# A change to a kernel

A Trainium2 kernel in Tile. Each change is traced through the code before it is run; then its result is given, and at the end why.

## The inputs

From the reference program:

~~~python
D_MODEL = 1024
BATCH = 1
SEQ = 512
DEPTH = 1
D_PLE = 256
M_HEADS = 4
M_QK = 128
M_V = 256
M_WIDTH = M_HEADS * M_V
M_CHUNK = 64
CONV_W = 4
A_HEADS = 8
A_DH = 64
A_WIDTH = A_HEADS * A_DH
IDX_HEADS = 8
IDX_DH = 64
TOPK_MAX = 256
Q_BLOCK = 128
REL_BUCKETS = 32
REL_MAX_DIST = 128
D_MIX = M_WIDTH + A_WIDTH
EPS = 1e-6
PROJ_SIZES = [
    M_HEADS * M_QK,
    M_HEADS * M_QK,
    M_WIDTH,
    M_WIDTH,
    M_WIDTH,
    2 * M_HEADS,
    A_WIDTH,
    A_WIDTH,
    A_WIDTH,
    A_WIDTH,
    IDX_HEADS * IDX_DH,
    IDX_DH,
    IDX_HEADS,
]
PROJ_TOTAL = int(sum(PROJ_SIZES))
SPLIT_POINTS = [int(v) for v in np.cumsum(PROJ_SIZES)[:-1]]
kernel_name = "hybrid_mlstm_dsa_parallel_heads"
_drawn_inputs = setup_inputs
def setup_inputs(seed: int = 0) -> dict:
    key = jax.random.key(seed)
    ks = jax.random.split(key, 16)
    f32 = jnp.float32
    x = jax.random.normal(ks[0], (BATCH, SEQ, D_MODEL), f32)
    p = jax.random.normal(ks[1], (DEPTH, BATCH, SEQ, D_PLE), f32)
    w_in = jax.random.normal(ks[2], (DEPTH, D_MODEL, PROJ_TOTAL), f32) * D_MODEL ** -0.5
    i_bias = 0.1 * jax.random.normal(ks[3], (DEPTH, M_HEADS), f32)
    f_bias = jnp.linspace(3.0, 6.0, M_HEADS, dtype=f32)[None] + 0.1 * jax.random.normal(ks[4], (DEPTH, M_HEADS), f32)
    b_gate = jnp.concatenate([i_bias, f_bias], axis=-1)
    conv_w = jax.random.normal(ks[5], (DEPTH, CONV_W, 2 * M_HEADS * M_QK), f32) * CONV_W ** -0.5
    w_out = jax.random.normal(ks[6], (DEPTH, D_MIX, D_MODEL), f32) * D_MIX ** -0.5
    norm_in = 1.0 + 0.1 * jax.random.normal(ks[7], (DEPTH, D_MODEL), f32)
    m_norm = 1.0 + 0.1 * jax.random.normal(ks[8], (DEPTH, M_WIDTH), f32)
    rel_bias = 0.5 * jax.random.normal(ks[9], (REL_BUCKETS, A_HEADS), f32)
    w_ple = jax.random.normal(ks[10], (DEPTH, D_PLE, D_MODEL), f32) * D_PLE ** -0.5
    w_ple_gate = jax.random.normal(ks[11], (DEPTH, D_MODEL, D_MODEL), f32) * D_MODEL ** -0.5
    norm_final = 1.0 + 0.1 * jax.random.normal(ks[12], (D_MODEL,), f32)
    return {"x": x, "p": p, "w_in": w_in, "b_gate": b_gate, "conv_w": conv_w, "w_out": w_out,
            "norm_in": norm_in, "m_norm": m_norm, "rel_bias": rel_bias, "w_ple": w_ple,
            "w_ple_gate": w_ple_gate, "norm_final": norm_final}
def setup_inputs(seed=0):
    import zlib
    import numpy as np
    out = dict(_drawn_inputs(seed))
    spreads = {}
    factors = {}
    for name, (base, spread) in spreads.items():
        noise = np.random.default_rng([zlib.crc32(name.encode()), seed]).standard_normal(out[name].shape)
        drawn = base * np.exp(spread * noise) if base else spread * noise
        out[name] = __import__('jax').numpy.asarray(drawn.astype(out[name].dtype))
    for name, factor in factors.items():
        out[name] = (out[name] * factor).astype(out[name].dtype)
    return out
~~~

## The kernel

This version passes the check below.

~~~python
import heapq
import math
from contextlib import ExitStack
from itertools import chain
import numpy as np
import concourse.bass as bass
import concourse.tile as tile
from concourse import mybir
from concourse.masks import make_identity
from concourse._compat import with_exitstack
F32 = mybir.dt.float32
F32R = mybir.dt.float32r
AF = mybir.ActivationFunctionType
OP = mybir.AluOpType
PSUM = bass.MemoryType.PSUM
DRAM = bass.MemoryType.DRAM
P = 128
S = 512
D = 1024
NT = S // P
KT = D // P
MH, MQK, MV = 4, 128, 256
AH, DH = 8, 64
IH, IDH = 8, 64
TOPK = min(256, S // 4)
BUCKETS, MAXDIST = 32, 128
DPLE = 256
EPS = 1e-6
NTMP, NHM, NKEEP = 7, 3, 37
COST_SC, COST_CV, COST_TK, COST_MX, RATE_M, RATE_A = 1.2, 1.6, 2.0, 2.0, 3.5, 3.2
SPLITP = range(40, 62, 2)
NR, NW, NS = 3, 4, 1
QK0 = 10
POOLW = (0, 1, 2)
SW = 1664
BIG = 1e30
C_MQ, C_MK, C_MV, C_MO, C_MZ = 0, 512, 1024, 2048, 3072
C_IF = 4096
C_AQ, C_AK, C_AV, C_AZ = 4104, 4616, 5128, 5640
C_IQ, C_IK, C_IW = 6152, 6664, 6728
@with_exitstack
def block_kernel(ctx: ExitStack, tc: tile.TileContext, x, p, w_in, b_gate, conv_w, w_out, norm_in,
                 m_norm, rel_bias, w_ple, w_ple_gate, norm_final, buckets, out):
    nc = tc.nc
    V, A, G, T = nc.vector, nc.scalar, nc.gpsimd, nc.tensor
    def pool(name, bufs=1, space=None):
        kw = {} if space is None else {"space": space}
        return ctx.enter_context(tc.tile_pool(name=name, bufs=bufs, **kw))
    cp = pool("const")
    wp = pool("weights")
    sp = pool("slots")
    dp = pool("scratch", space=DRAM)
    pp = pool("psum", space=PSUM)
    def urgent():
        return tc.high_priority(offset=4000)
    def slot(tag, bufs, dtype=F32, shape=(P, S), name=None):
        return sp.tile(list(shape), dtype, tag=tag, bufs=bufs, name=name or tag)
    def tmp(name, dtype=F32, shape=(P, S)):
        return slot("t", NTMP, dtype, shape, name)
    def keep(name, dtype=F32, shape=(P, S)):
        return slot("L", NKEEP, dtype, shape, name)
    def mm_bank(name):
        return pp.tile([P, S], F32, tag="mm", bufs=4, name=name)
    def x_bank(name, shape=(P, S)):
        return pp.tile(list(shape), F32, tag="x", bufs=4, name=name)
    def col(name, n=1, bufs=1):
        return cp.tile([P, n], F32, tag=name, bufs=bufs, name=name)
    def f(ap):
        return ap.bitcast(F32)
    xs = [[keep(f"x{i}_{c}") for c in range(2)] for i in range(NT)]
    with urgent():
        for i in range(NT):
            for c in range(2):
                nc.sync.dma_start(xs[i][c], x[0, i * P:(i + 1) * P, c * S:(c + 1) * S])
    vrows = cp.tile([48, P], F32, name="vrows")
    with urgent():
        nc.gpsimd.dma_start(vrows[0:8, :], norm_in[0].rearrange("(k p) -> k p", p=P))
        nc.gpsimd.dma_start(vrows[8:16, :], m_norm[0].rearrange("(k p) -> k p", p=P))
        nc.gpsimd.dma_start(vrows[16:48, :], conv_w[0].rearrange("j (k p) -> (j k) p", p=P))
    ident = cp.tile([P, P], F32, name="ident")
    make_identity(nc, ident)
    neghalf = col("neghalf", 16)
    G.memset(neghalf, -0.5)
    vcols = cp.tile([P, 56], F32, name="vcols")
    def g_in(kt):
        return vcols[:, kt:kt + 1]
    def g_m4(c):
        return vcols[:, 48 + c:49 + c]
    def cw(j, c):
        return vcols[:, 16 + 8 * j + c:17 + 8 * j + c]
    uH = sp.tile([P, KT, S], F32R, tag="uH", bufs=1, name="uH")
    uL = sp.tile([P, KT, S], F32R, tag="uL", bufs=1, name="uL")
    ss = cp.tile([P, NT, 4], F32, name="ss")
    KP = 2
    plan, loaded, ready, count = [], {}, {}, [0, 0, 0]
    def slab(src, k0, nk, cols):
        plan.append(([src[k0 * P:(k0 + nk) * P, c:c + m] for c, m in cols], nk))
    def load(k):
        srcs, nk = plan[k]
        n = sum(src.shape[1] for src in srcs)
        raw = wp.tile([P, KP * S], F32, tag="raw", bufs=NR, name="raw")[:, 0:nk * n].rearrange("p (k n) -> p k n", n=n)
        o = 0
        for src in srcs:
            m = src.shape[1]
            nc.sync.dma_start(raw[:, :, o:o + m], src.rearrange("(k p) c -> p k c", p=P))
            o += m
        loaded[k] = raw
    def split(k):
        raw = loaded.pop(k)
        nk, n = raw.shape[1:]
        h = wp.tile([P, KP * S], F32R, tag="wh", bufs=NW, name="wh")[:, 0:nk * n].rearrange("p (k n) -> p k n", n=n)
        l = wp.tile([P, KP * S], F32R, tag="wl", bufs=NW, name="wl")[:, 0:nk * n].rearrange("p (k n) -> p k n", n=n)
        ready[k] = h, l
        halves = [slice(0, nk // 2), slice(nk // 2, nk)]
        jobs.extend((k, A.activation, (h[:, q, :], raw[:, q, :], AF.Copy)) for q in halves)
        E = G if k in SPLITP else V
        jobs.extend((k, E.tensor_tensor, (l[:, q, :], raw[:, q, :], f(h)[:, q, :], OP.subtract)) for q in halves)
    jobs = []
    def work():
        k, fn, args = jobs.pop(0)
        fn(*args)
        if (not jobs or jobs[0][0] != k) and count[0] < len(plan):
            load(count[0])
            count[0] += 1
    def feed(k):
        while count[1] < min(k + NS + 1, len(plan)):
            split(count[1])
            count[1] += 1
        while jobs and jobs[0][0] <= k:
            work()
    def piece():
        k = count[2]
        feed(k)
        count[2] += 1
        return ready.pop(k)
    back, credit, clock, due, pace = [], [0.0], [0], [], [1.0]
    def later(n, fn, *args):
        heapq.heappush(due, (clock[0] + n, len(order), fn, args))
        order.append(None)
    order = []
    def tick():
        clock[0] += 1
        while due and due[0][0] <= clock[0]:
            _, _, fn, args = heapq.heappop(due)
            fn(*args)
        if jobs:
            work()
        credit[0] += pace[0]
        while back and credit[0] >= 0.0:
            g = back[0]
            cost = next(g, None)
            if cost is None:
                back.remove(g)
            else:
                credit[0] -= cost
        if not back:
            credit[0] = 0.0
    def pair(b):
        return [(C_AQ + P * b, P), (C_AK + P * b, P)]
    for cols in ([(C_IQ, S)], [(C_MQ, S)], [(C_MK, S)], [(C_MV, S)], [(C_MV + S, S)], [(C_MO, S)], [(C_MZ, S)],
                 [(C_MO + S, S)], [(C_MZ + S, S)], pair(0), [(C_AV, S)], pair(1), pair(2), pair(3), [(C_AZ, S)]):
        nk = KP * S // sum(m for _, m in cols)
        for k0 in range(0, KT, nk):
            slab(w_in[0], k0, nk, cols)
    for c in range(2):
        for k0 in range(0, 12, KP):
            slab(w_out[0], k0, KP, [(c * S, S)])
    for c in range(2):
        slab(w_ple[0], 0, 2, [(c * S, S)])
        for k0 in range(0, KT, KP):
            slab(w_ple_gate[0], k0, KP, [(c * S, S)])
    def dense_fm(nb, evac, tok0=0, name="fm"):
        nt = S - tok0
        banks = [mm_bank(f"{name}{b}") for b in range(nb)]
        k0 = 0
        while k0 < KT:
            h, l = piece()
            nk = h.shape[1]
            for b in range(nb):
                bs = slice(b * P, (b + 1) * P)
                for k in range(nk):
                    kt = k0 + k
                    T.matmul(banks[b][:, 0:nt], h[:, k, bs], uH[:, kt, tok0:], start=(kt == 0), stop=False)
                    T.matmul(banks[b][:, 0:nt], h[:, k, bs], uL[:, kt, tok0:], start=False, stop=False)
                    T.matmul(banks[b][:, 0:nt], l[:, k, bs], uH[:, kt, tok0:], start=False, stop=(kt == KT - 1))
                    if kt == KT - 1:
                        evac(b, banks[b])
                    tick()
                    yield
            k0 += nk
    def dense_tm(aH, aL, kts, evac, name="tm", late=False):
        banks = [mm_bank(f"{name}{i}") for i in range(NT)]
        for k0 in range(0, len(kts), KP):
            sub = kts[k0:k0 + KP]
            h, l = piece()
            steps = [(i, k) for i in range(NT) for k in range(KP)]
            if late and k0 + KP >= len(kts):
                steps.sort(key=lambda t: t[1])
            for i, k in steps:
                kt = sub[k]
                first = k0 + k == 0
                last = k0 + k == len(kts) - 1
                T.matmul(banks[i], aH(kt, i), h[:, k, :], start=first, stop=False)
                T.matmul(banks[i], aH(kt, i), l[:, k, :], start=False, stop=False)
                T.matmul(banks[i], aL(kt, i), h[:, k, :], start=False, stop=last)
                if last:
                    evac(i, banks[i])
                tick()
                yield
    def run(*gens):
        for g in gens:
            for _ in g:
                pass
    def weave(main, fill, rate):
        due = 0.0
        for k, _ in enumerate(main):
            due += rate(k)
            while due >= 1.0:
                due -= 1.0
                next(fill, None)
        run(fill)
    def u_h(kt, i):
        return uH[:, kt, i * P:(i + 1) * P]
    def u_l(kt, i):
        return uL[:, kt, i * P:(i + 1) * P]
    gb = cp.tile([P, 2], F32, name="gb")
    G.memset(gb[:, 0:1], 0.0)
    G.memset(gb[:, 1:2], 1.0)
    G.memset(gb[64:72, 1:2], float(IH) ** -0.5)
    NM = 108
    wv = w_in[0].rearrange("(k p) c -> p k c", p=P)
    qi, iqp, iqw, xt = {}, {}, {}, {}
    def evac_iq(b, ps):
        n = S - P
        half = [slice(0, 64), slice(64, 128)]
        for s in range(2):
            t = qi[2 * b + s] = keep(f"qi{2 * b + s}", F32R, (P, n))
            A.activation(t[half[s], :], ps[half[s], 0:n], AF.Copy, scale=IDH ** -0.5)
        for s in range(2):
            t = qi[2 * b + s]
            V.scalar_tensor_tensor(t[half[1 - s], :], ps[half[s], 0:n], IDH ** -0.5, f(t[half[s], :]),
                                   op0=OP.mult, op1=OP.subtract)
    def iq_step(b, kt):
        h, l = iqw[kt // KP]
        k, bs, n = kt % KP, slice(b * P, (b + 1) * P), S - P
        if b not in iqp:
            iqp[b] = mm_bank(f"iq{b}")
        T.matmul(iqp[b][:, 0:n], h[:, k, bs], uH[:, kt, P:], start=(kt == 0), stop=False)
        T.matmul(iqp[b][:, 0:n], l[:, k, bs], uH[:, kt, P:], start=False, stop=False)
        T.matmul(iqp[b][:, 0:n], h[:, k, bs], uL[:, kt, P:], start=False, stop=(kt == KT - 1))
    def misc_step(kt):
        T.matmul(mps[0:NM, :], mh[:, kt, :], uH[:, kt, :], start=(kt == 0), stop=False)
        T.matmul(mps[0:NM, :], ml[:, kt, :], uH[:, kt, :], start=False, stop=False)
        T.matmul(mps[0:NM, :], mh[:, kt, :], uL[:, kt, :], start=False, stop=(kt == KT - 1))
    def turn(kt, i):
        T.transpose(xt[kt][:, i * P:(i + 1) * P], xs[i][kt // 4][:, (kt % 4) * P:(kt % 4 + 1) * P], ident)
    def spread(i):
        T.transpose(rps[:, i * P:(i + 1) * P], ss[:, i, 3:4].to_broadcast([P, P]), ident)
    def weights(kt):
        q, k = kt // KP, kt % KP
        if k == 0:
            iqw[q] = [wp.tile([P, KP, S], F32R, tag=t, bufs=NW, name=t) for t in ("wh", "wl")]
        h, l = iqw[q]
        A.activation(h[:, k, :], loaded[q][:, k, :], AF.Copy)
        (G if kt in POOLW else V).tensor_tensor(l[:, k, :], loaded[q][:, k, :], f(h)[:, k, :], OP.subtract)
    us = {}
    def scaled(kt):
        us[kt] = tmp("u")
        V.scalar_tensor_tensor(us[kt], xt[kt], g_in(kt), rB, op0=OP.mult, op1=OP.mult)
    def high(kt):
        A.activation(uH[:, kt, :], us[kt], AF.Copy)
    def low(kt):
        V.tensor_tensor(uL[:, kt, :], us.pop(kt), f(uH[:, kt, :]), OP.subtract)
    load(0)
    load(1)
    EN = mybir.EngineType
    with tc.manual_schedule(engines={EN.PE, EN.DVE, EN.Activation, EN.Pool}):
        for kt in range(4):
            xt[kt] = mm_bank(f"xt{kt}")
        vps = x_bank("vps")
        xt[4], xt[5] = x_bank("xt4"), x_bank("xt5")
        rps = x_bank("rps")
        for i in range(NT):
            if i == 3:
                T.transpose(vps[:, 0:48], vrows, ident[0:48, 0:48])
                V.tensor_copy(vcols[:, 0:48], vps[:, 0:48])
                V.tensor_scalar(vcols[:, 48:56], vcols[:, 8:16], 0.25, None, op0=OP.mult)
            for kt in range(4):
                turn(kt, i)
            for c in range(2):
                junk = tmp("junk")
                A.activation(junk, xs[i][c], AF.Square, scale=D ** -0.5, accum_out=ss[:, i, c:c + 1])
            V.scalar_tensor_tensor(ss[:, i, 2:3], ss[:, i, 0:1], EPS, ss[:, i, 1:2], op0=OP.add, op1=OP.add)
            G.tensor_tensor(ss[:, i, 3:4], ss[:, i, 2:3], neghalf[:, 0:1], OP.pow)
        for i in range(3):
            spread(i)
        weights(0)
        turn(4, 0)
        turn(4, 1)
        turn(4, 2)
        spread(3)
        turn(4, 3)
        for i in range(NT):
            turn(5, i)
        rB = tmp("rB")
        A.activation(rB, rps, AF.Copy)
        xt[6] = x_bank("xt6")
        for i in range(NT):
            turn(6, i)
        for kt in range(KT):
            if kt == 0:
                scaled(0)
                scaled(1)
            high(kt)
            low(kt)
            if kt < KT - 1:
                weights(kt + 1)
            if kt < KT - 2:
                scaled(kt + 2)
            if kt == 0:
                mraw = wp.tile([P, KT, 80], F32, tag="raw", bufs=NR, name="mraw")
                nc.sync.dma_start(mraw[:, :, 0:72], wv[:, :, C_IK:C_IK + 72])
                nc.sync.dma_start(mraw[:, :, 72:80], wv[:, :, C_IF:C_IF + 8])
                nc.sync.dma_start(gb[72:76, 0:1], b_gate[0, 0:4].rearrange("(h o) -> h o", o=1))
                nc.sync.dma_start(gb[104:108, 0:1], b_gate[0, 4:8].rearrange("(h o) -> h o", o=1))
                load(2)
                load(3)
            if kt == 3:
                mh = wp.tile([P, KT, NM], F32R, tag="wh", bufs=NW, name="mh")
                ml = wp.tile([P, KT, NM], F32R, tag="wl", bufs=NW, name="ml")
                G.memset(f(mh)[:, :, 76:104], 0.0)
                G.memset(f(ml)[:, :, 76:104], 0.0)
                for a, b, n in ((0, 0, 76), (104, 76, 4)):
                    A.activation(mh[:, :, a:a + n], mraw[:, :, b:b + n], AF.Copy)
                    G.tensor_tensor(ml[:, :, a:a + n], mraw[:, :, b:b + n], f(mh)[:, :, a:a + n], OP.subtract)
            if kt == 7:
                feed(5)
            for b in range(min(kt + 1, 4)):
                for k in range(kt if b < kt or kt >= 4 else 0, kt + 1):
                    iq_step(b, k)
            if kt == 2:
                xt[7] = x_bank("xt7")
                for i in range(NT):
                    turn(7, i)
            if kt == 5:
                mps = x_bank("mps")
                for k in range(6):
                    misc_step(k)
            if kt == 6:
                for q in range(4):
                    loaded.pop(q)
                for q in range(4, 4 + NR):
                    load(q)
                count[:] = [4 + NR, 4, 4]
        misc_step(6)
        misc_step(7)
    ctx.enter_context(tc.manual_schedule(engines={EN.PE, EN.DVE, EN.Activation, EN.Pool}))
    for b in range(4):
        evac_iq(b, iqp[b])
    k1 = keep("ik1", F32R)
    k2 = keep("ik2", F32R)
    rw = [keep(f"rows{r}") for r in range(4)]
    for o in (0, 64):
        A.activation(k1[o:o + 64, :], mps[0:64, :], AF.Copy)
    A.activation(rw[0][64:76, :], mps[64:76, :], AF.Identity, bias=gb[64:76, 0:1], scale=gb[64:76, 1:2])
    A.activation(rw[0][96:108, :], mps[96:108, :], AF.Identity, bias=gb[96:108, 0:1])
    for o in (0, 64):
        V.tensor_tensor(k2[o:o + 64, :], mps[0:64, :], f(k1[0:64, :]), OP.subtract)
    iwt = cp.tile([P, NT, 12], F32, name="iwt")
    rb = cp.tile([BUCKETS, AH], F32, name="rb")
    nc.sync.dma_start(rb, rel_bias)
    oh = tmp("oh", shape=(BUCKETS, S))
    nc.sync.dma_start(oh, buckets)
    tv = sp.tile([P, SW], F32, tag="sH", bufs=1, name="tv")[0:AH, 0:S]
    V.memset(tv[:, 256:S], BIG)
    tdram = dp.tile([AH, P, S], F32, name="tdram")
    def prepare():
        yield 10.0
        iw_ps = x_bank("iw_ps")
        for i in range(1, NT):
            T.transpose(iw_ps[:, i * 12:(i + 1) * 12], rw[0][64:76, i * P:(i + 1) * P], ident[64:76, 64:76])
        yield 1.0
        V.tensor_copy(iwt[:, 1:, :], iw_ps[:, 12:48].rearrange("p (i c) -> p i c", c=12))
        tv_ps = x_bank("tv_ps")
        T.matmul(tv_ps[0:AH, :], rb, oh, start=True, stop=True)
        yield 2.0
        V.tensor_copy(tv[:, 0:256], tv_ps[0:AH, 0:256])
        yield 2.0
        nc.scalar.dma_start(tdram[:, :, 0:384],
                            tv[:, 0:384].rearrange("h (o c) -> h o c", o=1).to_broadcast([AH, P, 384]))
    def load_bias():
        t = sp.tile([P, AH, 2 * P], F32, tag="tz", bufs=1, name="tz")
        nc.scalar.dma_start(t, bass.AP(tensor=tdram.tensor, offset=tdram.offset + P - 1,
                                     ap=[[S - 1, P], [P * S, AH], [1, 2 * P]]))
        return t
    mqk = {}
    def conv(c, raw):
        y = mqk[c]
        for j in range(1, 4):
            V.scalar_tensor_tensor(y[:, j:], raw[:, 0:S - j], cw(3 - j, c), y[:, j:], op0=OP.mult, op1=OP.add)
            yield COST_CV
        A.activation(raw, y, AF.Tanh, scale=0.5)
        yield COST_CV
        V.scalar_tensor_tensor(y, raw, 1.0, y, op0=OP.add, op1=OP.mult)
        yield 1.0
    def evac_qk(c0):
        def go(b, ps):
            c = c0 + b
            y = mqk[c] = keep(f"mqk{c}")
            raw = keep(f"raw{c}")
            A.activation(raw, ps, AF.Copy)
            A.activation(y, ps, AF.Copy, scale=cw(3, c))
            back.insert(len(back) - 1, conv(c, raw))
        return go
    fr = [r[96:108, :] for r in rw]
    lr = [r[64:76, :] for r in rw]
    ones = col("ones")
    G.memset(ones, 1.0)
    OFF = [0, 512, 896, 1152]
    adram = dp.tile([MH, 1280], F32, name="adram")
    def sequences():
        A.activation(fr[1], fr[0], AF.Abs)
        A.activation(fr[2], fr[1], AF.Exp, scale=-1.0)
        yield 3.0
        A.activation(fr[1], fr[2], AF.Ln, bias=1.0)
        yield 3.0
        V.scalar_tensor_tensor(lr[2], fr[0], 0.0, fr[1], op0=OP.min, op1=OP.subtract)
        yield 1.0
        V.tensor_tensor_scan(lr[1], lr[2], lr[0], 0.0, op0=OP.add, op1=OP.max)
        yield 2.0
        arow = sp.tile([P, SW], F32, tag="sL", bufs=1, name="arow")
        ar = arow[64:76]
        for j in range(NT):
            n = S - j * P
            seg = ar[:, OFF[j]:OFF[j] + n]
            V.tensor_tensor_scan(seg, ones[64:76, :].to_broadcast([12, n]), lr[2][:, j * P:], 0.0, op0=OP.mult, op1=OP.add)
            yield 1.0
            V.tensor_tensor(lr[3][:, j * P:(j + 1) * P], lr[0][:, j * P:(j + 1) * P], seg[:, 0:P], OP.subtract)
            V.tensor_tensor(seg, seg, lr[1][:, j * P:], OP.subtract)
            yield 1.0
        later(2, nc.scalar.dma_start, adram, arow[72:76, 0:1280])
    sel, ended = {}, [False]
    def scores():
        def summed(sc, r, i, h):
            w = iwt[:, i, h:h + 1]
            if h == 0:
                V.tensor_scalar(sc, r, w, None, op0=OP.mult)
            else:
                V.scalar_tensor_tensor(sc, r, w, sc, op0=OP.mult, op1=OP.add)
        def causal(sc, i):
            G.affine_select(out=sc[:, i * P:], in_=sc[:, i * P:], compare_op=OP.is_ge, fill=-1e38, base=0,
                            pattern=[[-1, P]], channel_multiplier=1)
        for i in range(1, NT):
            n = (i + 1) * P
            sc = sel[i] = keep(f"sc{i}", shape=(P, n))
            for h in range(IH):
                ps = x_bank("is_ps", (P, n))
                lhs = qi[h][:, (i - 1) * P:i * P]
                T.matmul(ps, lhs, k1[:, 0:n], start=True, stop=False)
                T.matmul(ps, lhs, k2[:, 0:n], start=False, stop=True)
                r = tmp("relu", shape=(P, n))
                later(1, A.activation, r, ps, AF.Relu)
                later(2, summed, sc, r, i, h)
                yield COST_SC
            later(4, causal, sc, i)
    def topk():
        for r in range(TOPK // 8):
            for i in range(1, NT):
                m8 = col(f"m8_{i}", 8, bufs=2)
                V.max(out=m8, in_=sel[i])
                yield COST_TK / 2
                V.match_replace(out=sel[i], in_to_replace=m8, in_values=sel[i], imm_value=-3e38)
                yield COST_TK / 2
        for i in range(1, NT):
            V.tensor_scalar(sel[i], sel[i], -2e38, BIG, op0=OP.is_gt, op1=OP.mult)
            yield 1.0
        ended[0] = True
    back += [prepare(), scores(), sequences(), topk()]
    run(dense_fm(4, evac_qk(0), name="mq"), dense_fm(4, evac_qk(4), name="mk"))
    vH, vL = {}, {}
    def evac_mv(c):
        def go(i, ps):
            for d, dd in ((0, vH), (1, vL)):
                dd[i, c] = keep(f"v{d}_{i}_{c}", F32R, (P, 2, MV + 2))
            src = ps.rearrange("p (h v) -> p h v", h=2)
            G.memset(f(vH[i, c])[:, :, MV:], 1.0)
            G.memset(f(vL[i, c])[:, :, MV:], 0.0)
            A.activation(vH[i, c][:, :, 0:MV], src, AF.Copy)
            later(1, V.tensor_tensor, vL[i, c][:, :, 0:MV], src, f(vH[i, c])[:, :, 0:MV], OP.subtract)
        return go
    for c in range(2):
        run(dense_tm(u_h, u_l, list(range(KT)), evac_mv(c), name="mv"))
    gcol = cp.tile([P, 2, NT, MH], F32, name="gcol")
    def gate_columns():
        gc_ps = x_bank("gc_ps")
        for q, r in ((0, 3), (1, 1)):
            for i in range(NT):
                o = (q * NT + i) * 12
                T.transpose(gc_ps[:, o:o + 12], lr[r][:, i * P:(i + 1) * P], ident[64:76, 64:76])
            yield 1.0
        yield 1.0
        gc = gc_ps[:, 0:96].rearrange("p (q i c) -> p q i c", q=2, c=12)
        V.tensor_copy(gcol[:, 0], gc[:, 0, :, 8:12])
        V.tensor_scalar(gcol[:, 1], gc[:, 1, :, 8:12], -43.0, None, op0=OP.max)
        yield 2.0
        A.activation(gcol[:, 1], gcol[:, 1], AF.Exp, scale=-2.0)
        yield 2.0
        V.tensor_scalar(gcol[:, 1], gcol[:, 1], EPS, None, op0=OP.mult)
    back.insert(0, gate_columns())
    go = {}
    def evac_o(b0):
        def ev(b, ps):
            go[b0 + b] = keep(f"go{b0 + b}")
            A.activation(go[b0 + b], ps, AF.Tanh, scale=0.5)
        return ev
    def evac_z(b0):
        def ev(b, ps):
            sz = tmp("sz")
            g = go[b0 + b]
            A.activation(sz, ps, AF.Tanh, scale=0.5)
            later(1, V.scalar_tensor_tensor, sz, sz, 1.0, ps, OP.add, OP.mult)
            later(2, V.scalar_tensor_tensor, g, g, 1.0, sz, OP.add, OP.mult)
        return ev
    def gates_oz(c):
        yield from dense_fm(4, evac_o(4 * c), name="o")
        yield from dense_fm(4, evac_z(4 * c), name="z")
    mixH, mixL = {}, {}
    def split_mix(h):
        for c in (2 * h, 2 * h + 1):
            mixH[c], mixL[c] = keep(f"mixH{c}", F32R), keep(f"mixL{c}", F32R)
            A.activation(mixH[c], go[c], AF.Copy)
            yield COST_MX
            V.tensor_tensor(mixL[c], go[c], f(mixH[c]), OP.subtract)
            yield COST_MX
    qkH, qkL = {}, {}
    def split_qk(h):
        for c in (h, 4 + h):
            y = mqk.pop(c)
            qkH[c], qkL[c] = keep(f"qkH{c}", F32R), keep(f"qkL{c}", F32R)
            A.activation(qkH[c], y, AF.Copy)
            later(2, V.tensor_tensor, qkL[c], y, f(qkH[c]), OP.subtract)
    ex, sHL = {}, {}
    def decays_load(h, j):
        n = S - j * P
        e = ex[h, j] = tmp("e", shape=(P, n))
        nc.scalar.dma_start(e, bass.AP(tensor=adram.tensor, offset=adram.offset + h * 1280 + OFF[j],
                                       ap=[[0, P], [1, n]]))
    def decays(h, j):
        e = ex[h, j]
        G.affine_select(out=e[:, 0:P], in_=e[:, 0:P], compare_op=OP.is_ge, fill=-BIG, base=0,
                        pattern=[[1, P]], channel_multiplier=-1)
        later(2, A.activation, e, e, AF.Exp, gcol[:, 0, j, h:h + 1])
    def state_scores(h, j):
        if j == 0:
            sHL[h] = [sp.tile([P, SW], F32R, tag=t, bufs=1, name=t) for t in ("sH", "sL")]
        sH, sL = sHL[h]
        n = S - j * P
        seg = slice(OFF[j], OFF[j] + n)
        e = ex.pop((h, j))
        ps = x_bank("st_ps", (P, n))
        js, ts = slice(j * P, (j + 1) * P), slice(j * P, S)
        T.matmul(ps, qkH[4 + h][:, js], qkH[h][:, ts], start=True, stop=False)
        T.matmul(ps, qkH[4 + h][:, js], qkL[h][:, ts], start=False, stop=False)
        T.matmul(ps, qkL[4 + h][:, js], qkH[h][:, ts], start=False, stop=True)
        later(1, V.scalar_tensor_tensor, e, ps, 0.25 * MQK ** -0.5, e, OP.mult, OP.mult)
        later(2, A.activation, sH[:, seg], e, AF.Copy)
        later(3, V.tensor_tensor, sL[:, seg], e, f(sH[:, seg]), OP.subtract)
    def numerators(h, i):
        sH, sL = sHL[h]
        c = h // 2
        ps = x_bank("nm_ps", (P, MV + 2))
        for j in range(i + 1):
            o = OFF[j] + (i - j) * P
            aH, aL = sH[:, o:o + P], sL[:, o:o + P]
            bH, bL = vH[j, c][:, h % 2, :], vL[j, c][:, h % 2, :]
            T.matmul(ps, aH, bH, start=(j == 0), stop=False)
            T.matmul(ps, aH, bL, start=False, stop=False)
            T.matmul(ps, aL, bH, start=False, stop=(j == i))
        st = col("st", 4, bufs=4)
        hm = sp.tile([P, MV], F32, tag="hm", bufs=NHM, name="hm")
        def squares():
            A.activation(st[:, 0:1], ps[:, MV:MV + 1], AF.Square, scale=EPS ** 0.5)
            A.activation(hm, ps[:, 0:MV], AF.Square, scale=MV ** -0.5, accum_out=st[:, 1:2])
        def factor():
            V.scalar_tensor_tensor(st[:, 2:3], st[:, 0:1], gcol[:, 1, i, h:h + 1], st[:, 1:2], op0=OP.max, op1=OP.add)
            G.tensor_tensor(st[:, 3:4], st[:, 2:3], neghalf[:, 0:1], OP.pow)
        def turned():
            hp = x_bank("hp_ps", (P, MV))
            for q in range(2):
                T.transpose(hp[:, q * P:(q + 1) * P], hm[:, q * P:(q + 1) * P], ident)
            later(1, gate, hp)
        def gate(hp):
            for q in range(2):
                g = go[2 * h + q][:, i * P:(i + 1) * P]
                V.scalar_tensor_tensor(g, hp[:, q * P:(q + 1) * P], g_m4(2 * h + q), g, op0=OP.mult, op1=OP.mult)
            if i == NT - 1:
                back.insert(0, split_mix(h))
        later(1, squares)
        later(2, factor)
        later(4, A.activation, hm, ps[:, 0:MV], AF.Copy, 0.0, st[:, 3:4])
        later(8, turned)
    def mlstm():
        steps = [(fn, h, k) for h in range(MH) for fn in (state_scores, numerators) for k in range(NT)]
        for k, (fn, h, i) in enumerate(steps):
            fn(h, i)
            for ahead, prep in ((1, decays), (2, decays_load)):
                if k + ahead < len(steps) and steps[k + ahead][0] is state_scores:
                    later(1, prep, *steps[k + ahead][1:])
            if fn is numerators and i == 0 and h < MH - 1:
                later(2, split_qk, h + 1)
            yield
    az = {}
    def evac_az(b, ps):
        az[b] = keep(f"az{b}")
        A.activation(az[b], ps, AF.Tanh, scale=0.5)
        later(1, V.scalar_tensor_tensor, az[b], az[b], 1.0, ps, OP.add, OP.mult)
    av = {}
    def evac_av(i, ps):
        t = av[i] = sp.tile([P, AH, 2 * DH], F32R, tag="av", bufs=NT, name=f"av{i}")
        src = ps.rearrange("p (h d) -> p h d", h=AH)
        A.activation(t[:, :, 0:DH], src, AF.Copy)
        later(1, V.tensor_tensor, t[:, :, DH:], src, f(t)[:, :, 0:DH], OP.subtract)
    aq, ak1, ak2 = {}, {}, {}
    def evac_aqk(pair):
        def go(b, ps):
            half = [slice(0, 64), slice(64, 128)]
            for s in range(2):
                h, me, other = 2 * pair + s, half[s], half[1 - s]
                if b == 0:
                    t = aq[h] = keep(f"aq{h}", F32R)
                    later(s, A.activation, t[me, :], ps[me, :], AF.Copy, 0.0, -DH ** -0.5)
                    later(s + 2, V.scalar_tensor_tensor, t[other, :], ps[me, :], -DH ** -0.5, f(t[me, :]),
                          OP.mult, OP.subtract)
                else:
                    t1, t2 = ak1[h], ak2[h] = keep(f"ak1_{h}", F32R), keep(f"ak2_{h}", F32R)
                    for q, o in enumerate((me, other)):
                        later(2 * s + q, A.activation, t1[o, :], ps[me, :], AF.Copy)
                        later(2 * s + q + 4, V.tensor_tensor, t2[o, :], ps[me, :], f(t1[me, :]), OP.subtract)
        return go
    def attention():
        units = [(h, i) for h in range(AH) for i in range(NT)]
        prob, pt, ha = {}, {}, {}
        def masks(h, i):
            n = (i + 1) * P
            t = prob[h, i] = tmp("pr", shape=(P, n))
            if i > 1:
                G.tensor_scalar(t[:, 0:n - 256], sel[i][:, 0:n - 256], tz[:, h, 0:1], None, op0=OP.add)
            if i > 0:
                V.tensor_tensor(t[:, n - 256:], sel[i][:, n - 256:], tz[:, h, :], OP.add)
        def logits(h, i):
            n = (i + 1) * P
            ps = x_bank("lg_ps", (P, n))
            lhs = aq[h][:, i * P:n]
            T.matmul(ps, lhs, ak1[h][:, 0:n], start=True, stop=False)
            T.matmul(ps, lhs, ak2[h][:, 0:n], start=False, stop=True)
            sm = col("sm", 4, bufs=6)
            t = prob[h, i]
            def least():
                V.tensor_tensor_reduce(t, ps, tz[:, h, P:] if i == 0 else t, 1.0, 3e38, OP.add, OP.min, sm[:, 0:1])
            def norm():
                V.reciprocal(sm[:, 2:3], sm[:, 1:2])
                if i % 2 == 0:
                    V.tensor_scalar(t, t, sm[:, 2:3], None, op0=OP.mult)
            later(1, least)
            later(2, lambda: A.activation(t, t, AF.Exp, bias=sm[:, 0:1], scale=-1.0, accum_out=sm[:, 1:2]))
            later(3, norm)
            if i % 2:
                later(4, A.activation, t, t, AF.Copy, 0.0, sm[:, 2:3])
        def turned(t, i):
            return bass.AP(tensor=t.tensor, offset=t.offset + P * i, ap=[list(t.ap[0]), [3 * P, i + 1], [1, P]])
        def flip(h, tiles):
            if tiles[0] == 0:
                pt[h] = [sp.tile([P, SW], F32R, tag=n, bufs=1, name=n) for n in ("sH", "sL")]
            tH, tL = pt[h]
            ps = x_bank("pt_ps", (P, sum(tiles) + len(tiles), P))
            o = 0
            for i in tiles:
                pr = prob.pop((h, i))
                for j in range(i + 1):
                    T.transpose(ps[:, o + j, :], pr[:, j * P:(j + 1) * P], ident)
                part = ps[:, o:o + i + 1, :]
                later(1, A.activation, turned(tH, i), part, AF.Copy)
                later(2, V.tensor_tensor, turned(tL, i), part, f(turned(tH, i)), OP.subtract)
                o += i + 1
        def values(h):
            tH, tL = pt.pop(h)
            op = x_bank("av_ps")
            for j in range(NT):
                w, js = av[j][:, h, :], slice(4 * P * j, 4 * P * j + S - j * P)
                T.matmul(op[:, j * P:], w, tH[:, js], start=(j == 0), stop=False)
                T.matmul(op[:, j * P:], w, tL[:, js], start=False, stop=(j == NT - 1))
            b, s = h // 2, h % 2
            if s == 0:
                ha[b] = keep(f"ha{b}")
            lo = tmp("lo", shape=(DH, S))
            later(1, A.activation, lo, op[DH:, :], AF.Copy)
            later(2, V.tensor_tensor, ha[b][s * DH:(s + 1) * DH, :], op[0:DH, :], lo, OP.add)
        def close(b):
            c = 8 + b
            mixH[c] = keep(f"mixH{c}", F32R)
            mixL[c] = keep(f"mixL{c}", F32R)
            V.scalar_tensor_tensor(az[b], ha.pop(b), 0.5, az[b], op0=OP.mult, op1=OP.mult)
            later(1, A.activation, mixH[c], az[b], AF.Copy)
            later(2, V.tensor_tensor, mixL[c], az[b], f(mixH[c]), OP.subtract)
        n = len(units)
        turns_at, values_at = {}, {}
        for k, (h, i) in enumerate(units):
            turns_at.setdefault(k + (4 if i == 0 else 3), (h, []))[1].append(i)
        for h in range(AH):
            values_at[NT * h + 8] = h
        masks(*units[0])
        for k in range(NT * AH + 5):
            if k < n:
                logits(*units[k])
            if k + 1 < n:
                later(1, masks, *units[k + 1])
            if k in values_at:
                h = values_at[k]
                values(h)
                if h % 2:
                    later(4 if h > 3 else 48 if h == 1 else 24, close, h // 2)
            if k in turns_at:
                flip(*turns_at[k])
            yield
    def attention_in(b):
        return dense_fm(2, evac_aqk(b), name="aqk")
    hs, xr = {}, {}
    def evac_out(c):
        def ev(i, ps):
            t = hs[i, c] = keep(f"h{i}_{c}")
            V.tensor_tensor(t, ps, xr[c][:, i, :], OP.add)
            if c:
                later(2, turn_h, c, i, mm_bank("hT_ps").rearrange("p (k t) -> p k t", t=P))
        return ev
    def project(c):
        yield from dense_tm(lambda kt, i: mixH[kt][:, i * P:(i + 1) * P], lambda kt, i: mixL[kt][:, i * P:(i + 1) * P],
                            list(range(12)), evac_out(c), name="wo", late=c == 0)
    def load_residual(c):
        t = xr[c] = sp.tile([P, NT, S], F32, tag="tz", bufs=1, name=f"xr{c}")
        nc.sync.dma_start(t, x[0, :, c * S:(c + 1) * S].rearrange("(i p) c -> p i c", p=P))
    tz = load_bias()
    for k, _ in enumerate(gates_oz(0)):
        if k == 32:
            pace[0] = 0.6
        if k == QK0:
            split_qk(0)
        if k == QK0 + 12:
            decays_load(0, 0)
            decays_load(0, 1)
        if k == QK0 + 18:
            decays(0, 0)
    pace[0] = 0.8
    weave(mlstm(), chain(gates_oz(1), attention_in(0), dense_tm(u_h, u_l, list(range(KT)), evac_av, name="av")),
          lambda k: RATE_M)
    while not ended[0]:
        tick()
    pace[0] = 1.0
    out0 = project(0)
    weave(attention(), chain(attention_in(1), attention_in(2), attention_in(3), dense_fm(4, evac_az, name="az"),
                             (next(out0) for _ in range(40))), lambda k: RATE_A)
    load_residual(0)
    plt = sp.tile([P, SW], F32, tag="sH", bufs=1, name="plt")
    pl = plt[:, 0:NT * DPLE].rearrange("p (i c) -> p i c", c=DPLE)
    nc.sync.dma_start(pl, p[0, 0].rearrange("(i p) c -> p i c", p=P))
    run(out0)
    hH = sp.tile([P, KT, S], F32R, tag="uH", bufs=1, name="hH")
    hL = sp.tile([P, KT, S], F32R, tag="uL", bufs=1, name="hL")
    pH, pL = {}, {}
    def turn_h(c, i, ps):
        for k in range(4):
            T.transpose(ps[:, k, :], hs[i, c][:, k * P:(k + 1) * P], ident)
        dst = (slice(None), slice(4 * c, 4 * c + 4), slice(i * P, (i + 1) * P))
        later(1, A.activation, hH[dst], ps, AF.Copy)
        later(2, V.tensor_tensor, hL[dst], ps, f(hH[dst]), OP.subtract)
    def turns():
        for i in range(NT):
            turn_h(0, i, x_bank("hT_ps", (P, 4, P)))
            yield 4.0
        for k in range(2):
            ps = x_bank(f"ppt{k}")
            for i in range(NT):
                T.transpose(ps[:, i * P:(i + 1) * P], pl[:, i, k * P:(k + 1) * P], ident)
            pH[k], pL[k] = keep(f"pH{k}", F32R), keep(f"pL{k}", F32R)
            later(1, A.activation, pH[k], ps, AF.Copy)
            later(2, V.tensor_tensor, pL[k], ps, f(pH[k]), OP.subtract)
            yield 4.0
    ple = {}
    def ple_product(c):
        h, l = piece()
        for i in range(NT):
            ps = ple[i, c] = x_bank(f"ple{i}_{c}")
            for k in range(2):
                ts = slice(i * P, (i + 1) * P)
                T.matmul(ps, pH[k][:, ts], h[:, k, :], start=(k == 0), stop=False)
                T.matmul(ps, pH[k][:, ts], l[:, k, :], start=False, stop=False)
                T.matmul(ps, pL[k][:, ts], h[:, k, :], start=False, stop=(k == 1))
                tick()
    load_residual(1)
    back.append(turns())
    run(project(1))
    gf = sp.tile([P, SW], F32, tag="sL", bufs=1, name="gf")
    nc.sync.dma_start(gf[:, 0:D], bass.AP(tensor=norm_final.tensor, offset=norm_final.offset, ap=[[0, P], [1, D]]))
    gfin = [gf[:, c * S:(c + 1) * S] for c in range(2)]
    fs = [col(f"fs{i}", 4) for i in range(NT)]
    def soft(i, c, ps, o, n):
        sg = tmp("sgg", shape=(P, n))
        A.activation(sg, ps[:, o:o + n], AF.Tanh, scale=0.5)
        return sg
    def add(sg, i, c, o, n):
        t = hs[i, c][:, o:o + n]
        V.scalar_tensor_tensor(sg, sg, 1.0, ple[i, c][:, o:o + n], op0=OP.add, op1=OP.mult)
        V.scalar_tensor_tensor(t, sg, 0.5, t, op0=OP.mult, op1=OP.add)
    def square(sg, i, c, o, n, acc):
        A.activation(sg, hs[i, c][:, o:o + n], AF.Square, scale=D ** -0.5, accum_out=acc)
    def evac_gate0(i, ps):
        sg = soft(i, 0, ps, 0, S)
        later(1, add, sg, i, 0, 0, S)
        later(3, square, sg, i, 0, 0, S, fs[i][:, 0:1])
        later(5, V.tensor_tensor, hs[i, 0], hs[i, 0], gfin[0], OP.mult)
    def factor(i):
        r = fs[i][:, 3:4]
        V.tensor_scalar(r, fs[i][:, 0:1], fs[i][:, 1:2], EPS, op0=OP.add, op1=OP.add)
        G.tensor_tensor(r, r, neghalf[:, 0:1], OP.pow)
    def store(i):
        r = fs[i][:, 3:4]
        A.activation(hs[i, 0], hs[i, 0], AF.Copy, scale=r)
        V.scalar_tensor_tensor(hs[i, 1], hs[i, 1], r, gfin[1], op0=OP.mult, op1=OP.mult)
        nc.sync.dma_start(out[0, i * P:(i + 1) * P, S:], hs[i, 1])
        later(1, nc.scalar.dma_start, out[0, i * P:(i + 1) * P, 0:S], hs[i, 0])
    def evac_gate1(i, ps):
        sg = soft(i, 1, ps, 0, S)
        later(1, add, sg, i, 1, 0, S)
        later(3, square, sg, i, 1, 0, S, fs[i][:, 1:2])
        later(4, factor, i)
        later(6, store, i)
    def evac_last(i, parts):
        r, w = fs[i][:, 3:4], S // 2
        for q, ps in enumerate(parts):
            o = q * w
            sg = soft(i, 1, ps, o, w)
            if q == 0:
                later(1, add, sg, i, 1, o, w)
                later(2, square, sg, i, 1, o, w, fs[i][:, 1:2])
                later(3, V.tensor_scalar, r, fs[i][:, 1:2], fs[i][:, 0:1], EPS, OP.add, OP.add)
                yield
            else:
                add(sg, i, 1, o, w)
                t = hs[i, 1][:, o:]
                V.tensor_tensor_reduce(sg, t, t, 1.0 / D, 0.0, OP.mult, OP.add, fs[i][:, 2:3])
                V.tensor_tensor(r, r, fs[i][:, 2:3], OP.add)
        G.tensor_tensor(r, r, neghalf[:, 0:1], OP.pow)
        for q in range(2):
            cs = slice(q * w, (q + 1) * w)
            V.scalar_tensor_tensor(hs[i, 1][:, cs], hs[i, 1][:, cs], r, gfin[1][:, cs], op0=OP.mult, op1=OP.mult)
            A.activation(hs[i, 0][:, cs], hs[i, 0][:, cs], AF.Copy, scale=r)
            nc.sync.dma_start(out[0, i * P:(i + 1) * P, S + q * w:S + (q + 1) * w], hs[i, 1][:, cs])
        nc.scalar.dma_start(out[0, i * P:(i + 1) * P, 0:S], hs[i, 0])
        yield
    def h_h(kt, i):
        return hH[:, kt, i * P:(i + 1) * P]
    def h_l(kt, i):
        return hL[:, kt, i * P:(i + 1) * P]
    ple_product(0)
    run(dense_tm(h_h, h_l, list(range(KT)), evac_gate0, name="wg"))
    ple_product(1)
    wg = []
    def gate_step(i, ps, cs, kt):
        if kt // KP == len(wg):
            wg.append(piece())
        h, l = wg[kt // KP]
        T.matmul(ps[:, cs], h_h(kt, i), h[:, kt % KP, cs], start=(kt == 0), stop=False)
        T.matmul(ps[:, cs], h_h(kt, i), l[:, kt % KP, cs], start=False, stop=False)
        T.matmul(ps[:, cs], h_l(kt, i), h[:, kt % KP, cs], start=False, stop=(kt == KT - 1))
        tick()
    two = [mm_bank(f"wg{i}") for i in range(2)]
    for k0 in range(0, KT, KP):
        for i in range(2):
            for k in range(KP):
                gate_step(i, two[i], slice(0, S), k0 + k)
            if k0 + KP == KT:
                evac_gate1(i, two[i])
    ps = mm_bank("wg2")
    for kt in range(KT):
        gate_step(2, ps, slice(0, S), kt)
    evac_gate1(2, ps)
    parts = [mm_bank(f"wg3_{q}") for q in range(2)]
    done = evac_last(3, parts)
    for q, ps in enumerate(parts):
        for kt in range(KT):
            gate_step(3, ps, slice(q * S // 2, (q + 1) * S // 2), kt)
        if q:
            while due:
                _, _, fn, args = heapq.heappop(due)
                fn(*args)
        next(done)
def _bucket_table():
    t = np.zeros((BUCKETS, S), np.float32)
    exact = BUCKETS // 2
    for c in range(256):
        d = 255 - c
        b = d
        if d >= exact:
            v = np.log(np.float32(d) / np.float32(exact)) / np.float32(math.log(MAXDIST / exact))
            b = min(exact + int(np.float32(v) * np.float32(BUCKETS - exact)), BUCKETS - 1)
        t[b, c] = -1.0
    return t
_INS = ["x", "p", "w_in", "b_gate", "conv_w", "w_out", "norm_in", "m_norm", "rel_bias", "w_ple",
        "w_ple_gate", "norm_final"]
def kernel(**inputs):
    import concourse.bacc as _bacc
    from concourse.bass_utils import run_bass_kernel_spmd as _run
    nc = _bacc.Bacc("TRN2", target_bir_lowering=False, num_devices=1)
    arrays, args = {}, []
    named = [(n, np.ascontiguousarray(inputs[n])) for n in _INS] + [("buckets", _bucket_table())]
    for name, a in named:
        arrays[f"in_{name}_dram"] = a
        args.append(nc.dram_tensor(f"in_{name}_dram", a.shape, mybir.dt.from_np(a.dtype), kind="ExternalInput").ap())
    args.append(nc.dram_tensor("out_0_dram", (1, S, D), F32, kind="ExternalOutput").ap())
    with tile.TileContext(nc) as tc:
        block_kernel(tc, *args)
    r = _run(nc, [arrays], core_ids=[0])
    return r.results[0]["out_0_dram"]
~~~

## The check

Each version is built for the chip and then run in the instruction-level simulator with its race detector on. The run must end, and the outputs must be finite and agree with the reference within bounds. A version can fail by a data race, a semaphore race, a deadlock, NaN or inf, wrong values, a read of memory that it has not written, or a refusal by the build. The simulator fills memory that was never written with NaN and refuses most reads of bytes that still belong to an earlier tile. Tile gives a tile its slot at its first write; tiles of one tag take their slots in the order in which the code first writes them, while other ready work may be reordered; a deadlock over slots is found when the kernel is built. The race detector takes semaphore waits and drains, with what follows from them, as order. Queue order serves between TensorE's matmuls and transposes, except in the row-tile case below; on another engine it does not order a compute instruction's write after an earlier compute instruction's read, whatever the distance. It also counts as data races, when nothing orders them, two engines on one PSUM bank and 32-partition quadrant, reads included; two matmuls from different row tiles of one tiling mode into one bank and quadrant; and two Pool instructions in which different Q7 cores both read or both write the same 16 partitions, the cores being counted from each operand's start partition. A wait on an engine's compute instruction covers its earlier compute instructions. Most reads of SBUF or PSUM bytes last written under another tensor's name are refused, padding included.

## Change 1, to the kernel above

~~~diff
--- before.py
+++ after.py
@@ -27,7 +27,7 @@
 DPLE = 256
 EPS = 1e-6
 NTMP, NHM, NKEEP = 7, 3, 37
-COST_SC, COST_CV, COST_TK, COST_MX, RATE_M, RATE_A = 1.2, 1.6, 2.0, 2.0, 3.5, 3.2
+COST_SC, COST_CV, COST_TK, COST_MX, RATE_M, RATE_A = 1.2, 1.6, 2.0, 2.0, 3.5, 3.9
 SPLITP = range(40, 62, 2)
 NR, NW, NS = 3, 4, 1
 QK0 = 10
@@ -156,15 +156,16 @@
         if not back:
             credit[0] = 0.0
     def pair(b):
-        return [(C_AQ + P * b, P), (C_AK + P * b, P)]
+        return [(C_AK + P * b, P), (C_AQ + P * b, P)]
     for cols in ([(C_IQ, S)], [(C_MQ, S)], [(C_MK, S)], [(C_MV, S)], [(C_MV + S, S)], [(C_MO, S)], [(C_MZ, S)],
                  [(C_MO + S, S)], [(C_MZ + S, S)], pair(0), [(C_AV, S)], pair(1), pair(2), pair(3), [(C_AZ, S)]):
         nk = KP * S // sum(m for _, m in cols)
         for k0 in range(0, KT, nk):
             slab(w_in[0], k0, nk, cols)
-    for c in range(2):
-        for k0 in range(0, 12, KP):
-            slab(w_out[0], k0, KP, [(c * S, S)])
+    for half in (range(0, 8, KP), range(8, 12, KP)):
+        for c in range(2):
+            for k0 in half:
+                slab(w_out[0], k0, KP, [(c * S, S)])
     for c in range(2):
         slab(w_ple[0], 0, 2, [(c * S, S)])
         for k0 in range(0, KT, KP):
@@ -626,7 +627,7 @@
             half = [slice(0, 64), slice(64, 128)]
             for s in range(2):
                 h, me, other = 2 * pair + s, half[s], half[1 - s]
-                if b == 0:
+                if b == 1:
                     t = aq[h] = keep(f"aq{h}", F32R)
                     later(s, A.activation, t[me, :], ps[me, :], AF.Copy, 0.0, -DH ** -0.5)
                     later(s + 2, V.scalar_tensor_tensor, t[other, :], ps[me, :], -DH ** -0.5, f(t[me, :]),
@@ -634,8 +635,8 @@
                 else:
                     t1, t2 = ak1[h], ak2[h] = keep(f"ak1_{h}", F32R), keep(f"ak2_{h}", F32R)
                     for q, o in enumerate((me, other)):
-                        later(2 * s + q, A.activation, t1[o, :], ps[me, :], AF.Copy)
-                        later(2 * s + q + 4, V.tensor_tensor, t2[o, :], ps[me, :], f(t1[me, :]), OP.subtract)
+                        later(s + q, A.activation, t1[o, :], ps[me, :], AF.Copy)
+                        later(2 * s + q + 3, V.tensor_tensor, t2[o, :], ps[me, :], f(t1[me, :]), OP.subtract)
         return go
     def attention():
         units = [(h, i) for h in range(AH) for i in range(NT)]
@@ -646,7 +647,7 @@
             if i > 1:
                 G.tensor_scalar(t[:, 0:n - 256], sel[i][:, 0:n - 256], tz[:, h, 0:1], None, op0=OP.add)
             if i > 0:
-                V.tensor_tensor(t[:, n - 256:], sel[i][:, n - 256:], tz[:, h, :], OP.add)
+                G.tensor_tensor(t[:, n - 256:], sel[i][:, n - 256:], tz[:, h, :], OP.add)
         def logits(h, i):
             n = (i + 1) * P
             ps = x_bank("lg_ps", (P, n))
@@ -718,26 +719,26 @@
                 h = values_at[k]
                 values(h)
                 if h % 2:
-                    later(4 if h > 3 else 48 if h == 1 else 24, close, h // 2)
+                    later(4 if h > 3 else 40 if h == 1 else 14, close, h // 2)
             if k in turns_at:
                 flip(*turns_at[k])
             yield
     def attention_in(b):
         return dense_fm(2, evac_aqk(b), name="aqk")
-    hs, xr = {}, {}
-    def evac_out(c):
+    hs = {}
+    def load_residual(c):
+        for i in range(NT):
+            hs[i, c] = keep(f"h{i}_{c}")
+            nc.sync.dma_start(hs[i, c], x[0, i * P:(i + 1) * P, c * S:(c + 1) * S])
+    def evac_out(c, half):
         def ev(i, ps):
-            t = hs[i, c] = keep(f"h{i}_{c}")
-            V.tensor_tensor(t, ps, xr[c][:, i, :], OP.add)
-            if c:
+            V.tensor_tensor(hs[i, c], ps, hs[i, c], OP.add)
+            if half and c:
                 later(2, turn_h, c, i, mm_bank("hT_ps").rearrange("p (k t) -> p k t", t=P))
         return ev
-    def project(c):
+    def project(c, half):
         yield from dense_tm(lambda kt, i: mixH[kt][:, i * P:(i + 1) * P], lambda kt, i: mixL[kt][:, i * P:(i + 1) * P],
-                            list(range(12)), evac_out(c), name="wo", late=c == 0)
-    def load_residual(c):
-        t = xr[c] = sp.tile([P, NT, S], F32, tag="tz", bufs=1, name=f"xr{c}")
-        nc.sync.dma_start(t, x[0, :, c * S:(c + 1) * S].rearrange("(i p) c -> p i c", p=P))
+                            list(range(8, 12) if half else range(8)), evac_out(c, half), name="wo", late=half and c == 0)
     tz = load_bias()
     for k, _ in enumerate(gates_oz(0)):
         if k == 32:
@@ -755,14 +756,14 @@
     while not ended[0]:
         tick()
     pace[0] = 1.0
-    out0 = project(0)
+    later(75, load_residual, 0)
+    later(105, load_residual, 1)
     weave(attention(), chain(attention_in(1), attention_in(2), attention_in(3), dense_fm(4, evac_az, name="az"),
-                             (next(out0) for _ in range(40))), lambda k: RATE_A)
-    load_residual(0)
+                             project(0, 0), project(1, 0)), lambda k: RATE_A)
     plt = sp.tile([P, SW], F32, tag="sH", bufs=1, name="plt")
     pl = plt[:, 0:NT * DPLE].rearrange("p (i c) -> p i c", c=DPLE)
     nc.sync.dma_start(pl, p[0, 0].rearrange("(i p) c -> p i c", p=P))
-    run(out0)
+    run(project(0, 1))
     hH = sp.tile([P, KT, S], F32R, tag="uH", bufs=1, name="hH")
     hL = sp.tile([P, KT, S], F32R, tag="uL", bufs=1, name="hL")
     pH, pL = {}, {}
@@ -775,7 +776,7 @@
     def turns():
         for i in range(NT):
             turn_h(0, i, x_bank("hT_ps", (P, 4, P)))
-            yield 4.0
+            yield 2.0
         for k in range(2):
             ps = x_bank(f"ppt{k}")
             for i in range(NT):
@@ -783,7 +784,7 @@
             pH[k], pL[k] = keep(f"pH{k}", F32R), keep(f"pL{k}", F32R)
             later(1, A.activation, pH[k], ps, AF.Copy)
             later(2, V.tensor_tensor, pL[k], ps, f(pH[k]), OP.subtract)
-            yield 4.0
+            yield 2.0
     ple = {}
     def ple_product(c):
         h, l = piece()
@@ -795,9 +796,8 @@
                 T.matmul(ps, pH[k][:, ts], l[:, k, :], start=False, stop=False)
                 T.matmul(ps, pL[k][:, ts], h[:, k, :], start=False, stop=(k == 1))
                 tick()
-    load_residual(1)
     back.append(turns())
-    run(project(1))
+    run(project(1, 1))
     gf = sp.tile([P, SW], F32, tag="sL", bufs=1, name="gf")
     nc.sync.dma_start(gf[:, 0:D], bass.AP(tensor=norm_final.tensor, offset=norm_final.offset, ap=[[0, P], [1, D]]))
     gfin = [gf[:, c * S:(c + 1) * S] for c in range(2)]
@@ -827,12 +827,12 @@
         V.scalar_tensor_tensor(hs[i, 1], hs[i, 1], r, gfin[1], op0=OP.mult, op1=OP.mult)
         nc.sync.dma_start(out[0, i * P:(i + 1) * P, S:], hs[i, 1])
         later(1, nc.scalar.dma_start, out[0, i * P:(i + 1) * P, 0:S], hs[i, 0])
-    def evac_gate1(i, ps):
+    def evac_gate1(i, ps, at=(1, 3, 4, 6)):
         sg = soft(i, 1, ps, 0, S)
-        later(1, add, sg, i, 1, 0, S)
-        later(3, square, sg, i, 1, 0, S, fs[i][:, 1:2])
-        later(4, factor, i)
-        later(6, store, i)
+        later(at[0], add, sg, i, 1, 0, S)
+        later(at[1], square, sg, i, 1, 0, S, fs[i][:, 1:2])
+        later(at[2], factor, i)
+        later(at[3], store, i)
     def evac_last(i, parts):
         r, w = fs[i][:, 3:4], S // 2
         for q, ps in enumerate(parts):
@@ -882,7 +882,7 @@
     ps = mm_bank("wg2")
     for kt in range(KT):
         gate_step(2, ps, slice(0, S), kt)
-    evac_gate1(2, ps)
+    evac_gate1(2, ps, (2, 5, 7, 13))
     parts = [mm_bank(f"wg3_{q}") for q in range(2)]
     done = evac_last(3, parts)
     for q, ps in enumerate(parts):
~~~

### Trace

1. Hunks in order.
 - `RATE_A` 3.2 to 3.9: fill steps per attention trip.
 - `pair`: K columns before Q columns in a slab. `w_out` slabs: kts 0-7 for both c, then kts 8-11 for both c.
 - `evac_aqk`: b == 1 is now Q, and the K delays shorten. Touches "mm" banks and tag "L".
 - `masks`: one add moves from V to G; operands are `t`, `sel`, `tz`.
 - `close` delays 48/24 become 40/14.
 - `load_residual` now DMAs x into `hs` (tag "L", 4 tiles per c); `xr` in tag "tz" is gone; `evac_out` adds in place; `project(c, half)`.
 - `later(75, load_residual, 0)` and `later(105, load_residual, 1)`; the fill chain now ends with `project(0, 0), project(1, 0)`.
 - `turns` yields 2.0; `evac_gate1` takes `at`, used for row 2.

2. Slab order against consumers. Consumption is pair 1, 2, 3, AZ, then project(0,0), (1,0), (0,1), (1,1). The plan gives w_out as half 0 c 0, half 0 c 1, half 1 c 0, half 1 c 1. Lengths are 4+4+2+2 slabs, and `dense_tm` takes len(kts)/2 pieces, the same. Indices agree.

3. K/Q swap. Slab columns 0:128 are K, so b == 0 is K and takes the else branch; b == 1 is Q and takes `aq`. With a K evac, `t1[me]` is emitted at offset s (at most 1) and `t2` at 2s+q+3 (at least 3), so `t2` always follows its source. Q: copy at s, subtract at s+2. Both closed.

4. Pool mask. `G.tensor_tensor(t[:, n - 256:], sel[i][:, n - 256:], tz[:, h, :], OP.add)` has three SBUF operands starting at partition 0. The Trainium skill bars GpSimd from PSUM, and each Q7 core serves its own 16 partitions here, so no two cores share partitions. Closed.

5. Fill count. attention_in yields 2*8 = 16 steps, three times 48; az is 32 (steps 49-80); project(0,0) is 4*8 = 32 (81-112); project(1,0) is 113-144. Attention has NT*AH+5 = 37 trips; 37*3.9 = 144.3. Fill steps done before trip k are floor(3.9k): k=8: 31, k=12: 46, k=16: 62, k=20: 78, k=21: 81, k=22: 85, k=23: 89, k=36: 140. One fill step is one tick.

6. Are the names present when read? Head 2 starts at k=8, and pair 1 is evacuated by step 16. `az[b]` is made at steps 74, 76, 78, 80; closes fall at 46+40 = 86, 78+14 = 92, 109+4 = 113, 140+4 = 144. `hs[i,0]` is made at tick 75, and evac_out(0,0) starts at step 106. `hs[i,1]` is made at tick 105, and its evac starts at step 138. `mixH[11]` is made at tick 144 and written at 145; it is read at the last four steps of project(0,1). No missing name.

7. Tag "L", 37 slots. The `hs` tiles used to come after attention and now come inside it. Does the new load fit? Live tiles at the write of `az[3]` (step 80, between trips 20 and 21):
 - `sel[1..3]`: 3, since `masks` reads them through head 7.
 - `mixH/mixL` 0..7: 16, read by project(0,0) and project(1,0), neither of which has begun.
 - `ha[0]` (first written after k=8, read by close at tick 86) and `ha[1]` (written after k=16, close at 92): 2.
 - Head 5 `aq, ak1, ak2`: 3. Its logits are trips 20..23, and the last, which reads all of `ak1[5][:, 0:n]`, is trip 23, after step 89. Head 4 ended at trip 19 and is not counted.
 - Pair 3, heads 6 and 7, written at steps 44-50: 6.
 - `hs[0..3, 0]`, DMAed at tick 75: 4.
 - `az[0..3]`: 4; `az[0]` stays until close(0).
 Sum: 3+16+2+3+6+4+4 = 38, one more than 37.

8. Is some counted tile gone earlier? `go` was released into mix and is not in the list; the v, qk, row and qi tiles ended before attention; pr and lo use tag "t". The old version at this step had RATE 3.2, so trip 24 or 25: sel 3, mix 16, ha 3, pair 3's 6, az 4, giving 32 and no `hs`. The overflow comes from the four residual tiles, and the count stands.

9. Could `az[3]` simply wait? It is first written after the `hs` tiles and after az[0..2], so in tag order it is the 38th and needs a release. Candidates:
 - `ha[0]`: released by close(0) on V at tick 86.
 - Head 5: released by PE at trip 23, after step 89.
 - mix tiles: released in project(1,0), later still.
 - `hs`: read at step 106 and after.

10. V and A under `manual_schedule`. `A.activation(az[b], ps, AF.Tanh, scale=0.5)` for b=3 holds A. `later(1, V.scalar_tensor_tensor, az[b], az[b], 1.0, ps, ...)` is emitted at tick 80 and waits for that A write, so V holds too, ahead of close(0) at tick 86. `ha[0]` therefore cannot be released first.

11. PE. project(0,0) takes four "mm" banks of 4. At steps 81-86 rows 0..2 take the banks of az 0..2, whose V reads are done. At steps 87-88 row 3 needs the fourth bank, still held by az3's `ps`, whose last reader is the stuck V instruction. PE stops at step 87. Trip 23 lies after step 89 in PE's order, so head 5's tiles are not released.

12. The cycle: A write of az[3] waits for an "L" slot; the slot waits for PE trip 23 or V close(0); PE waits at step 87 for az3's bank; the bank waits for V; V waits for A. Every manual engine is fixed in this order. Only SP is outside the manual list, and its `hs` DMAs need just a slot, available for all four at tick 75 (live total 35). Delaying them does not help, since tag order keeps them ahead of az[3].

13. Remaining places. `later(105, load_residual, 1)` is also short of slots at its moment, but its DMA wait could be met by head 6 ending at trip 27. The in-place `V.tensor_tensor(hs[i, c], ps, hs[i, c], OP.add)` has one PSUM input, which is legal. `at=(2, 5, 7, 13)` fits within the 16 ticks of row 3, and the flush of `due` covers the rest. Nothing found in these.

14. Weighing. Values, operand legality and names close. The only fault is the slot count of 38 against `NKEEP` 37 at `az[3]`, closing a cycle through A, V and PE. It is met when the kernel is built. The remaining doubt is the count being out by one. The forecast is a deadlock over slots.

Verdict before the run: it deadlocks (chance of passing: 14 in 100).

### Result

The version deadlocked.

~~~text
DeadlockException: Deadlock detected!
Tile raw_3672 (needed by I-3673, InstDMACopy from kernel.py::105) is waiting for a slot of tag 'raw' (without tag= or offset=, a tile's tag is its name) of pool 'weights' (bufs=3); all of that tag's slots are held by raw_3425, raw_3507, raw_3580.
Tile az3_3625 (needed by I-3626, InstActivation from kernel.py::616) is waiting for a slot of tag 'L' of pool 'slots' (bufs=37); all of that tag's slots are held by ak1_5_3100, ak1_6_3261, ak1_7_3263, ak2_5_3101, ak2_6_3262, ak2_7_3264, aq5_3150, aq6_3315, aq7_3316, az0_3550, az1_3575, az2_3589, h0_0_3561, h1_0_3563, h2_0_3565, h3_0_3567, ha0_3138, ha1_3448, mixH0_2044, mixH1_2084, mixH2_2334, mixH3_2380, mixH4_2637, mixH5_2670, mixH6_2898, mixH7_2921, mixL0_2045, mixL1_2085, mixL2_2335, mixL3_2381, mixL4_2638, mixL5_2671, mixL6_2899, mixL7_2922, sc1_521, sc2_610, sc3_723.
Tile wo3_3635 (needed by I-3698, InstMatmult from kernel.py::204) is waiting for a slot of tag 'mm' of pool 'psum' (bufs=4); all of that tag's slots are held by az3_3327, wo0_3632, wo1_3633, wo2_3634.
If the tiles on a line above must be live at the same time, raise bufs= for their tag or give some of them another tag.
  line 919, in kernel: with tile.TileContext(nc) as tc:
~~~

## Trying a fix

Steps 7 and 12 hold: the 37 holders of "L" include h0_0 to h3_0, ha0 and head 5's three tiles, so az3 is the 38th. wo3 then lacks az3's "mm" bank. `later(75, load_residual, 0)` set it off. The loads must follow the releases at trips 23 and 27.

~~~diff
--- before.py
+++ after.py
@@ -757,6 +757,6 @@
         tick()
     pace[0] = 1.0
-    later(75, load_residual, 0)
-    later(105, load_residual, 1)
+    later(90, load_residual, 0)
+    later(110, load_residual, 1)
     weave(attention(), chain(attention_in(1), attention_in(2), attention_in(3), dense_fm(4, evac_az, name="az"),
                              project(0, 0), project(1, 0)), lambda k: RATE_A)
~~~

Without residual tiles az[3] makes 34. Close(0) and trip 23 leave 31 before tick 90, so the first load makes 35, ready for step 106. The peak to tick 105 is 36; trip 27 leaves 33, and the second load at tick 110 makes at most 37, before its use at step 138. No SBUF is added. The counts are tight at tick 110, and a race hidden behind the deadlock in the Pool mask or the regrouped projection remains possible. Chance of passing: 82 in 100.

The patched version passed the check.

The run confirms the slot count as the cause and that the two delays, 90 and 110, clear it; the patched version was not run on a chip. The patch cures the fault for the check and gives up only some prefetch lead. "The loads must follow the releases at trips 23 and 27" is too strong: a load's DMA may itself wait for a slot. No run tested 105 alone.

## Why change 1 failed

The deciding rule, from the check's text: a tag has only its `bufs` slots, and its tiles are first written in code order, so an early prefetch can stand in front of a compute tile. Before the change the residual went into tag "tz" after attention, and its sums took "L" slots later still, so step 80 had 32 live "L" tiles.

On a chip. The build stops while the instructions are being ordered, so no program exists and nothing reaches a chip.

The trace in hindsight. The forecast before the first run was right. Steps 7 and 9 to 12 decided it and hold.

The result settles step 14's doubt about a count out by one. Step 13's view of tick 105 was not run, since the patched version moves that load to tick 110.

To carry over. When a prefetch into a shared tag is moved earlier, list the tag's live tiles at each later first write, and check whether the releases they wait for are queued behind that write on a fixed-order engine or behind a bank it holds.
